# A change to a kernel

A Trainium2 kernel in raw Bass. Each change is traced through the code before it is run; then its result is given, and at the end why.

## The inputs

From the reference program:

~~~python
D_MODEL = 1024
BATCH = 1
SEQ = 512
DEPTH = 1
A_HEADS = 8
A_KV_HEADS = 2
A_HEAD_DIM = 64
WINDOW = 128
BLOCK = 128
N_BUCKETS = 32
MAX_DISTANCE = 128
B_HEADS = 4
B_KEY_DIM = 64
B_VAL_DIM = 128
B_RANK = 16
GATE_TAU = 16.0
CHUNK = 64
N_GROUPS = 4
EXPERTS_PER_GROUP = 8
TOP_K = 2
D_EXPERT = 256
EPS = 1e-6
NEG_INF = -1e30
IN_SPLITS = (
    A_HEADS * A_HEAD_DIM,
    A_KV_HEADS * A_HEAD_DIM,
    A_KV_HEADS * A_HEAD_DIM,
    B_HEADS * B_KEY_DIM,
    B_HEADS * B_KEY_DIM,
    B_HEADS * B_VAL_DIM,
    B_HEADS * B_VAL_DIM,
    B_RANK,
    D_MODEL,
    D_MODEL,
)
IN_WIDTH = sum(IN_SPLITS)
kernel_name = "hybrid_swa_gla_hier_moe_encoder"
_drawn_inputs = setup_inputs
def setup_inputs(seed: int = 0) -> dict:
    key = jax.random.key(seed)
    ks = jax.random.split(key, 22)
    f32 = jnp.float32
    def nrm(k, shape, scale):
        return jax.random.normal(k, shape, f32) * scale
    bk = B_HEADS * B_KEY_DIM
    return {
        "x": nrm(ks[0], (BATCH, SEQ, D_MODEL), 1.0),
        "w_in": nrm(ks[1], (DEPTH, D_MODEL, IN_WIDTH), D_MODEL ** -0.5),
        "rel_bias": nrm(ks[2], (N_BUCKETS, A_HEADS), 0.5),
        "attn_sink": nrm(ks[3], (DEPTH, A_HEADS), 0.5),
        "gla_wr_fwd": nrm(ks[4], (DEPTH, B_RANK, bk), B_RANK ** -0.5),
        "gla_br_fwd": nrm(ks[5], (DEPTH, bk), 0.1),
        "gla_wr_bwd": nrm(ks[6], (DEPTH, B_RANK, bk), B_RANK ** -0.5),
        "gla_br_bwd": nrm(ks[7], (DEPTH, bk), 0.1),
        "gla_norm": 1.0 + nrm(ks[8], (DEPTH, B_VAL_DIM), 0.01),
        "w_branch_a": nrm(ks[9], (DEPTH, A_HEADS * A_HEAD_DIM, D_MODEL), (A_HEADS * A_HEAD_DIM) ** -0.5),
        "w_branch_b": nrm(ks[10], (DEPTH, B_HEADS * B_VAL_DIM, D_MODEL), (B_HEADS * B_VAL_DIM) ** -0.5),
        "w_out": nrm(ks[11], (DEPTH, D_MODEL, D_MODEL), D_MODEL ** -0.5),
        "norm_mix": 1.0 + nrm(ks[12], (DEPTH, D_MODEL), 0.01),
        "norm_ffn": 1.0 + nrm(ks[13], (DEPTH, D_MODEL), 0.01),
        "router_group_w": nrm(ks[14], (DEPTH, D_MODEL, N_GROUPS), D_MODEL ** -0.5),
        "router_group_b": nrm(ks[15], (DEPTH, N_GROUPS), 0.01),
        "router_expert_w": nrm(ks[16], (DEPTH, D_MODEL, N_GROUPS * EXPERTS_PER_GROUP), D_MODEL ** -0.5),
        "router_expert_b": nrm(ks[17], (DEPTH, N_GROUPS * EXPERTS_PER_GROUP), 0.01),
        "expert_w_gate": nrm(ks[18], (DEPTH, N_GROUPS, EXPERTS_PER_GROUP, D_MODEL, D_EXPERT), D_MODEL ** -0.5),
        "expert_w_up": nrm(ks[19], (DEPTH, N_GROUPS, EXPERTS_PER_GROUP, D_MODEL, D_EXPERT), D_MODEL ** -0.5),
        "expert_w_down": nrm(ks[20], (DEPTH, N_GROUPS, EXPERTS_PER_GROUP, D_EXPERT, D_MODEL), D_EXPERT ** -0.5),
        "norm_final": 1.0 + nrm(ks[21], (D_MODEL,), 0.01),
    }
def setup_inputs(seed=0):
    import zlib
    import numpy as np
    out = dict(_drawn_inputs(seed))
    spreads = {}
    factors = {'attn_sink': 28.272,
     'gla_br_bwd': 2.861,
     'gla_norm': 17.917,
     'router_group_b': 44.267,
     'router_expert_b': 14.642,
     'norm_final': 30.056,
     'rel_bias': 2.855,
     'norm_ffn': 4.923}
    for name, (base, spread) in spreads.items():
        noise = np.random.default_rng([zlib.crc32(name.encode()), seed]).standard_normal(out[name].shape)
        drawn = base * np.exp(spread * noise) if base else spread * noise
        out[name] = __import__('jax').numpy.asarray(drawn.astype(out[name].dtype))
    for name, factor in factors.items():
        out[name] = (out[name] * factor).astype(out[name].dtype)
    return out
~~~

## The kernel

This version passes the check below. Parts that the changes do not touch are left out, as marked.

~~~python
import math
from contextlib import ExitStack
import numpy as np
import concourse.bass as bass
from concourse import mybir
F32 = mybir.dt.float32
F32R = mybir.dt.float32r
BF16 = mybir.dt.bfloat16
I32 = mybir.dt.int32
U32 = mybir.dt.uint32
ALU = mybir.AluOpType
ACT = mybir.ActivationFunctionType
AX = mybir.AxisListType.X
P = 128
SEQ = 512
D = 1024
NT = SEQ // P
KC = D // P
# ... lines 19 to 38 left out
GW = TOKW // NGRP
GATE_A, GATE_B = TOK0 + TOKW, TOK0 + TOKW + D
SLOTS = 64
PAIRS = EXPERTS // 2
LAST = PAIRS - 2
ROUNDS = SEQ // SLOTS
NOWHERE = 2 * SEQ * 2
_at = 0
CONST = {}
# ... lines 48 to 89 left out
def hybrid_encoder(nc, x, w_in, rel_bias, attn_sink, wr_f, br_f, wr_b, br_b, gla_norm, w_a, w_b, w_out,
# ... lines 91 to 96 left out
    with ctx:
# ... lines 98 to 101 left out
        def place_at(at, name, width, dt=F32):
            with ExitStack() as gap:
                if at:
                    gap.enter_context(nc.sbuf_tensor(f"below_{name}", [P, at], F32))
                return gap.enter_context(nc.sbuf_tensor(name, [P, width], dt))
# ... lines 107 to 111 left out
        K = {n: cst[:, a:b] for n, (a, b) in CONST.items()}
# ... lines 113 to 127 left out
        place = sb("place", [P, 2 * NT])
        by_pair = sb("by_pair", [P, 2 * NT, PAIRS], F32R)[:, :, :]
        pi = sb("pi", [P, 5, 2 * NT], I32)
        UNIT = float(2 ** 23)
        pf = sb("pf", [P, 2, 2 * NT])
        wts = sb("wts", [P, 2, NT])
        ztab, gtab = sb("ztab", [P, P], I32), sb("gtab", [P, P], I32)
# ... lines 135 to 167 left out
        JOBW = KC * GW
# ... lines 169 to 215 left out
        hnT = v3(place_at(0, "hnT", KC * 512), 512)
        TURNED = ((0, 1), (2, 3), (4, 5), (3, 5))
        hot = place_at(D, "hot", 2 * NT * P, F32R)[:, :].rearrange("p (k n) -> p k n", k=2 * NT)
        SMALL = XL
# ... lines 220 to 230 left out
        both_halves = place_at(YA + 2 * WSLOT + D + SEQ, "both_halves", NG + EXPERTS)
# ... lines 232 to 245 left out
        EXTRA = (7, 8, 9, 4, 5, 6)
# ... lines 247 to 259 left out
        assert all(arrived[LAST - 1, m_] == 128 for m_ in range(3)) and (LAST - 1) % 4 == 1
        xg_in, xg_extra, xg_last = (place_at(a_, n_, D)[:, :] for a_, n_ in
                                    ((XL + D, "xg"), (MG, "xg_extra"), (YA + WSLOT + (NT - 1) * 2 * D, "xg_last")))
# ... lines 263 to 268 stand in the diff
        gfin = place_at(YA + WSLOT + NT * 2 * D, "gfin", D)[:, :]
        junk3 = place_at(YA + WSLOT + NT * 2 * D + D, "squares3", D)
        ylast = [[place_at(MG + (2 * i_ + j_) * D, f"ylast{i_}{j_}", D, F32R)[:, :] for j_ in range(2)] for i_ in range(2)]
        spare = YA + WSLOT + NT * 2 * D + 2 * D
        owner = v3(place_at(spare, "owner", 2 * SEQ, F32R), SEQ)
        two_rows = place_at(spare + 2 * SEQ, "two_rows", P // 2)[:, :]
        assert spare + 2 * SEQ + P // 2 <= YA + 2 * WSLOT
# ... lines 276 to 280 left out
        TABLE, WEIGHTS = slice(256, 384), slice(384, 512)
        wtab = place_at(SMALL + 768 + 4 * NT, "slot_weights", P)[:, :]
        dealt = place_at(SMALL + 768 + 4 * NT, "dealt_slots", P)[:, :]
        lastw = place_at(SMALL + 768 + 4 * NT + P, "last_tokens", 3 + 2 * NT)
        tokf, rel4, wcol = lastw[:, 0:2], v3(lastw[:, 2:2 + 2 * NT], NT), lastw[:, 2 + 2 * NT:3 + 2 * NT]
        bank = [ctx.enter_context(nc.psum_tensor(f"bank{i}", [P, 512], F32)) for i in range(4)]
        mid_rows = ctx.enter_context(nc.psum_tensor("mid_rows", [P, D], F32))
# ... lines 288 to 293 left out
        names = """ident_in const_in norm_in onehot_in small_in rows_in0 rows_in1 rows_in2 rows_in3 v_out toep_in res_in gain_in
# ... lines 295 to 301 left out
            hT_done hnT_outA hnT_outD rl_done lt_out rl_out rexp_in rexp_done selb_done cb_done rank_done hot_done first_done cnt_done tabs_done act_done
# ... lines 303 to 328 left out
        def job_view(w, J):
            n = {"q": 256, "k": P, "tok": GW}[jobs[J][0]]
            at = (J % 2) * JOBW
# ... lines 332 to 362 left out
        def weights(n, m, e, a, b):
            at = ring[EXTRA[2 * m + e] if n is None else place_of[n, m, e]]
# ... lines 365 to 395 left out
        def _(sp):
# ... lines 397 to 413 left out
            def load_first(cs, sem):
                at = TOK0 + GW * jobs[0][1]
                sp.dma_start(raw1_view(cs.start // 4)[:, cs.start % 4:(cs.stop - 1) % 4 + 1, :],
                             w_rows[:, cs, at:at + GW]).then_inc(sem, 16)
            load_rows(0)
            sp.dma_start(K["ident"], c_mat[:, IDENT:IDENT + P]).then_inc(s["ident_in"], 16)
# ... lines 420 to 425 left out
            for k in range(2, 2 * len(jobs)):
# ... lines 427 to 441 left out
                else:
                    at = K0 if what[0] == "k" else TOK0 + GW * what[1]
                    n = P if what[0] == "k" else GW
                    sp.dma_start(dst, w_rows[:, cs, at:at + n]).then_inc(raw1_in[k % RAWS], 16)
            def load_unit(u):
# ... lines 447 to 450 left out
                if kind == "gate":
                    at = (GATE_A, GATE_B)[side] + P * j
                    sp.dma_start(dst.rearrange("p (c n) -> p c n", c=KC), w_rows[:, :, at:at + P]).then_inc(to, 16)
# ... lines 454 to 522 left out
            sp.wait_ge(s["rl_done"], 4)
            load_part(21)
            sp.wait_ge(s["rl_done"], 6)
# ... lines 526 to 531 stand in the diff
            load_part(22)
            def used(m, n):
                sp.wait_ge(s[("g_done", "u2_done", "dn_done")[m]], (n + 2, n + 1, 2 * (n + 1))[m])
# ... lines 535 to 575 left out
        def _(pool):
# ... lines 577 to 580 left out
            def inverse_root(dst, sums, n):
                nc.gpsimd.tensor_scalar(dst, sums, 1.0 / n, EPS, ALU.mult, ALU.add).then_inc(s["mean_done"], 1)
# ... lines 583 to 613 left out
            pool.wait_ge(s["hT_done"], 2 * NT)
            nc.gpsimd.memset(xg_in, 0.0).then_inc(s["zeroed"], 1)
            pool.wait_ge(s["zeroed"], 8)
            def gather(t, n, k, prev, to=None):
# ... lines 618 to 624 stand in the diff
                                        bounds_check=SEQ - 1, oob_is_err=False).then_inc(s[f"gathered{k}"], 16)
            def scatter(t, n, k):
                pool.wait_ge(s["y_outA"], n + 2)
                nc.gpsimd.tensor_copy(zcol[:, k:k + 1], ztab[:, bass.ds(t, 1)]).then_inc(s["zcol_done"], 1)
                pool.wait_ge(s["y_outD"], n + 2)
                pool.sem_inc(s["pool_step"], 1)
                pool.wait_ge(s["zcol_done"], n + 1)
                pool.sem_inc(s["pool_step"], 1)
                pool.indirect_dma_start(out=z_dram, out_offset=bass.IndirectOffsetOnAxis(ap=zcol[:, k:k + 1], axis=0),
                                        in_=y_sb, in_offset=None,
                                        bounds_check=2 * SEQ - 1, oob_is_err=False).then_inc(s[f"scattered{k}"], 16)
            def first_gather(k):
                pool.indirect_dma_start(out=xg[k], out_offset=None, in_=hn_dram,
                                        in_offset=bass.IndirectOffsetOnAxis(ap=gtab[:, k:k + 1], axis=0),
# ... lines 639 to 645 stand in the diff
                    gather(n + 2, n + 2, n % 2, True)
                else:
                    pool.wait_ge(s["dn_done"], 2 * (LAST - 1))
# ... lines 649 to 655 left out
            with pool.If(again > 0):
                pool.wait_ge(s["tabs_done"], 3)
                pool.sem_inc(s["pool_step"], 1)
                done = pool.alloc_register("pool_pairs_done")
                pool.reg_mov(done, 0)
                with pool.Fori(0, ROUNDS - 1) as r:
                    with pool.Fori(0, PAIRS) as j:
                        act_ = pool.value_load(acti[0:1, bass.ds(PAIRS * r + j, 1)], min_val=0, max_val=1)
                        with pool.If(act_ > 0):
                            dv = pool.snap(done, min_val=0, max_val=P)
                            n = LAST + dv
                            pool.wait_ge(s["xt_done"], 2 * n)
                            pool.sem_inc(s["pool_step"], 1)
# ... lines 669 to 671 left out
                            pool.sem_inc(s["pool_step"], 1)
                            pool.reg_add(done, done, 1)
            pool.sem_inc(s["moe_done"], 1)
# ... lines 675 to 678 left out
        def _(pe):
            mm = nc.tensor.matmul
            def tr(out_, in_):
                n = in_.shape[0]
                return nc.tensor.transpose(out_, in_, K["ident"][0:n, 0:n])
# ... lines 684 to 689 left out
            def turn_x(t):
                pe.wait_ge(s["xn_done"], t + 1)
                if t == NT - 1:
                    pe.wait_ge(s["xl_done"], 2)
                for c in range(KC):
                    if t == 2 and c == 4:
                        pe.wait_ge(s["gcol_done"], 1)
                    ins = tr(bank[XB[t][c // 4]][:, (c % 4) * P:(c % 4 + 1) * P], x_in[:, t, c * P:(c + 1) * P])
                    if c % 4 == 3:
                        ins.then_inc(s["xT_done"], 1)
# ... lines 700 to 707 left out
            tr(bank[KC - 1][:, 0:KC], g8).then_inc(s["gc_done"], 1)
# ... lines 709 to 757 left out
            mm(bank[5][0:HEADS, :], relb, onehot, start=True, stop=True).then_inc(s["v_done"], 1)
# ... lines 759 to 772 left out
            def logits(i):
# ... lines 774 to 784 left out
                qs, ks = slice(b * P, (b + 1) * P), slice(kb[0] * P, (kb[-1] + 1) * P)
                mm(out_, q2[:, h, qs], kh[:, kv, ks], start=True, stop=False)
                mm(out_, q2[:, h, qs], kl[:, kv, ks], start=False, stop=True).then_inc(s["lg_done"], 1)
# ... lines 788 to 852 left out
            def low_rank(b):
# ... lines 854 to 857 left out
                mm(bank[ZB[b]][:, :], rT[0:96, b * P:(b + 1) * P], wr3[0:96, :], start=True, stop=True).then_inc(s["z_done"], 1)
            def whole_decay(b):
                pe.wait_ge(s["la_done"], NT + 2)
                for h in range(GH):
                    at = (h * NT + b) * 2
# ... lines 863 to 907 left out
            def outputs(b):
# ... lines 909 to 916 left out
                for h in range(GH):
# ... lines 918 to 920 left out
                    ins = mm(o[:, cols], qdT[:, h, b * P:(b + 1) * P], st[:, b, cols], start=False, stop=True,
                             skip_group_check=True)
# ... lines 923 to 953 left out
            def keep_busy(n):
                for _ in range(n):
                    mm(bank[0][:, :], onesb[:, :], cst[:, IDENT:IDENT + 256].bitcast(BF16), start=True, stop=True, skip_group_check=True)
            def project(k, c):
                ts, ns = slice((k // 2) * P, (k // 2 + 1) * P), slice((k % 2) * 512, (k % 2 + 1) * 512)
# ... lines 959 to 976 left out
                project(k, KC - 2)
                project(k, KC - 1).then_inc(s["wo_done"], 1)
# ... lines 979 to 992 stand in the diff
                    ins = mm(bank[LT_BANK[t0]][at:at + NG + EXPERTS, ts], rw[:, c, :], hnT[:, c, ts],
                             start=(c < 2), stop=(c >= KC - 2), skip_group_check=True)
                ins.then_inc(s["rl_done"], 1)
            def token_major(t0, t1, n):
# ... lines 997 to 999 left out
                for t in range(t0, t1):
                    ins = mm(bank[1 if t < 2 else 3][:, t * (NG + EXPERTS):(t + 1) * (NG + EXPERTS)], turned_lg[0:BOTH, t * P:(t + 1) * P],
# ... lines 1002 to 1013 left out
            mm(bank[5][:, 0:NT * EXPERTS], onesb[0:1, :], pair_base.unsqueeze(1).to_broadcast([1, NT, EXPERTS]),
               start=True, stop=False, skip_group_check=True)
            mm(bank[5][:, 0:NT * EXPERTS], onesb[0:1, :], unit_base[:, 0:1].to_broadcast([1, NT * EXPERTS]),
               start=False, stop=False, skip_group_check=True)
            keep_busy(22)
            pe.wait_ge(s["selb_done"], 1)
            for t in range(NT):
                for u in range(t + 1):
                    ins = mm(bank[5][:, t * EXPERTS:(t + 1) * EXPERTS], (beforeb if u == t else onesb)[:, :], selb[:, u, :],
                             start=False, stop=(u == t), skip_group_check=True)
            ins.then_inc(s["rank_done"], 1)
            for u in range(NT):
# ... lines 1026 to 1057 stand in the diff
                for c in range(KC):
                    ins = tr(bank[c // 4][:, (c % 4) * P:(c % 4 + 1) * P], xv[:, c, :])
                    if c % 4 == 3:
                        ins.then_inc(s["xt_done"], 1)
# ... lines 1062 to 1071 stand in the diff
                    if c == KC - 1 or (halved and c == KC // 2 - 1):
                        ins.then_inc(s[("g_done", "u2_done")[m]], 1)
            def turn_h(n):
                pe.wait_ge(s["h_done"], n + 1)
                hv = h_sb.rearrange("p (q j) -> p j q", j=2)
                for j in range(2):
                    ins = tr(bank[3][:, j * P:(j + 1) * P], hv[:, j, :])
                ins.then_inc(s["ht_done"], 1)
            def down(n, own, k, loads):
# ... lines 1081 to 1084 left out
                for f in range(2):
                    for j in range(2):
                        for e in range(2):
                            ins = mm(bank[4 + f][e * SLOTS:(e + 1) * SLOTS, :], hT[:, j, e * SLOTS:(e + 1) * SLOTS],
                                     down_rows(own, e, j, f), start=(j == 0), stop=(j == 1), skip_group_check=True)
# ... lines 1090 to 1096 stand in the diff
                if n + 1 < LAST:
                    turn_x(n + 1, (n + 1) % 2, (n + 1) // 2 + 1)
                turn_h(n)
# ... lines 1100 to 1106 left out
            with pe.If(again > 0):
# ... lines 1108 to 1110 left out
                with pe.Fori(0, ROUNDS - 1) as r:
                    with pe.Fori(0, PAIRS) as j:
                        act_ = pe.value_load(acti[0:1, bass.ds(PAIRS * r + j, 1)], min_val=0, max_val=1)
                        with pe.If(act_ > 0):
                            dv = pe.snap(done, min_val=0, max_val=P)
                            n = LAST + dv
                            turn_x(n, 2, dv + 1)
# ... lines 1118 to 1122 left out
            def last_turn(i):
                k = (LAST + i) % 2
                pe.wait_ge(s[f"gathered{k}"], 16 * ((LAST + i) // 2 + 1))
                xv = (xg_in, xg_last)[i].rearrange("p (q c) -> p c q", c=KC)
                for c in range(KC):
                    ins = tr(bank[c // 4][:, (c % 4) * P:(c % 4 + 1) * P], xv[:, c, :])
# ... lines 1129 to 1210 left out
        def _(act):
# ... lines 1212 to 1222 left out
            def first_high(q):
                act.wait_ge((raw1_in[0], raw1_in[1], None, s["second_in"])[q], 16)
                raw, h, _ = first_piece(q)
                A(h, raw, ACT.Copy).then_inc(s["hi_done"], 1)
# ... lines 1227 to 1232 left out
            def split_high(k):
                J = k // 2
# ... lines 1235 to 1242 left out
            def queries(g):
                for v in range(2):
                    rows = slice(v * DH, (v + 1) * DH)
                    A(q2[rows, v * GRP + g, :], bank[g][rows, :], ACT.Copy, scale=DH ** -0.5).then_inc(s["q_hi"], 1)
            def tok_evac(n):
                g, t = TOK_ORDER[n // NT], n % NT
                act.wait_ge(s["tokp_done"], n + 1)
                A(tok[:, t, g * GW:(g + 1) * GW], bank[5 + n % 2][:, 0:GW], ACT.Copy).then_inc(s["tok_out"], 1)
            squares_x(0)
            act.wait_ge(s["gc_done"], 1)
            A(gcol[:], bank[KC - 1][:, 0:KC], ACT.Copy).then_inc(s["gcol_done"], 1)
# ... lines 1254 to 1277 left out
            for v in range(2):
                for o in (v, 1 - v):
                    A(kh[o * DH:(o + 1) * DH, v, :], bank[4][v * DH:(v + 1) * DH, :], ACT.Copy).then_inc(s["k_hi"], 1)
# ... lines 1281 to 1302 left out
            def pT_evac(i):
# ... lines 1304 to 1307 left out
                A(pT[:, i // GRP % 2, 0:nk, (i % GRP) * P:(i % GRP + 1) * P],
                  bank[2 + i % 2][:, 0:nk * P].rearrange("p (k n) -> p k n", k=nk), ACT.Copy).then_inc(s["ptT_out"], 1)
# ... lines 1310 to 1313 left out
            def split_high2(u):
# ... lines 1315 to 1317 left out
                A(wh2[:, u % 2, :], raw2[:, u % 2, :], ACT.Copy).then_inc(s["hi_done"], 1)
# ... lines 1319 to 1324 left out
            def rT_evac():
                act.wait_ge(s["rt_done"], 1)
                act.wait_ge(s["zeroed"], 5)
                for at in (0, 64):
                    A(rT[at:at + RANK, :], bank[0][0:RANK, :], ACT.Copy).then_inc(s["lr_hi"], 1)
            def wr_high():
                act.wait_ge(s["zeroed"], 2)
                for at in (0, 32):
                    A(wr3[at:at + RANK + 1, :], wr, ACT.Copy).then_inc(s["lr_hi"], 1)
# ... lines 1334 to 1375 left out
            def qk_evac(b):
# ... lines 1377 to 1382 left out
                A(kiT[:, b % 2, :], bank[TB[1]][:, :], ACT.Copy).then_inc(s["kt_out"], 1)
# ... lines 1384 to 1397 left out
            def merged_high(j):
# ... lines 1399 to 1401 left out
                A(mgh[:, j, :], mg[:, j, :], ACT.Copy).then_inc(s["mh_done"], 1)
# ... lines 1403 to 1435 left out
            def turned_rows(t):
                act.wait_ge(s["hT_done"], 2 * t + 1)
                A(hnT[:, 0:4, t * P:(t + 1) * P], bank[TURNED[t][0]][:, :].rearrange("p (c n) -> p c n", c=4), ACT.Copy
                  ).then_inc(s["hnT_outA"], 1)
            def turned_logits(t0, t1, routed):
                act.wait_ge(s["rl_done"], routed)
                A(turned_lg[0:BOTH, t0 * P:t1 * P], bank[LT_BANK[t0]][0:BOTH, t0 * P:t1 * P], ACT.Copy).then_inc(s["lt_out"], 1)
            for t in range(3):
                row_squares(t)
# ... lines 1445 to 1450 stand in the diff
            turned_logits(2, 3, 3)
            turned_logits(3, 4, 4)
            act.wait_ge(s["rexp_in"], 1)
# ... lines 1454 to 1459 stand in the diff
            def silu(n):
                act.wait_ge(s["u2_done"], n + 1)
                A(h_silu, bank[2][:, 0:FE], ACT.Silu).then_inc(s["silu2_done"], 1)
            def y_evac(n, k, waits, weight):
# ... lines 1464 to 1466 left out
                A(y_sb[:, 0:512], bank[4][:, :], ACT.Copy, scale=weight).then_inc(s["y_outA"], 1)
            def act_body(n, k, waits, following=True):
                silu(n)
                if following:
                    x_evac(n + 1)
                if n == 0:
                    act.wait_ge(s["ws_out"], 1)
# ... lines 1474 to 1480 stand in the diff
            again = act.value_load(acti[0:1, (ROUNDS - 1) * PAIRS:(ROUNDS - 1) * PAIRS + 1], min_val=0, max_val=1)
            with act.If(again > 0):
                done = act.alloc_register("act_pairs_done")
                act.reg_mov(done, 0)
                with act.Fori(0, ROUNDS - 1) as r:
                    with act.Fori(0, PAIRS) as j:
                        act_ = act.value_load(acti[0:1, bass.ds(PAIRS * r + j, 1)], min_val=0, max_val=1)
                        with act.If(act_ > 0):
                            dv = act.snap(done, min_val=0, max_val=P)
                            n = LAST + dv
                            x_evac(n)
# ... lines 1492 to 1495 left out
            def last_x(i):
                act.wait_ge(s["lx_done"], 2 * i + 1)
                A(xgT[:, 0:4, :], bank[0][:, :].rearrange("p (c n) -> p c n", c=4), ACT.Copy).then_inc(s["lx_out"], 1)
# ... lines 1499 to 1501 left out
            def last_high(i):
                for f in range(2):
                    act.wait_ge(s["ldn_done"], 2 * i + f + 1)
                    A(ylast[i][0][:, f * 512:(f + 1) * 512], bank[4 + f][:, :], ACT.Copy, scale=wtab[:, LAST + i:LAST + i + 1]
# ... lines 1506 to 1513 left out
            for f in range(2):
                act.wait_ge(s["ly_lo"], 2 + f + 1)
                A(mid_rows[:, f * 512:(f + 1) * 512], x2[:, 2, f * 512:(f + 1) * 512], ACT.Copy).then_inc(s["mid_in"], 1)
            for t in range(NT):
# ... lines 1518 to 1524 left out
                A(rstd3[:, t:t + 1], ss3[:, t:t + 1], ACT.Copy, scale=1.0 / D, bias=EPS).then_inc(s["ssA_done"], 1)
        @block.vector
        def _(dve):
# ... lines 1528 to 1533 left out
            def link(ins):
                dve.wait_ge(s["dve_step"], step(ins))
            def bc(ap, n):
                return ap.unsqueeze(len(ap.shape)).to_broadcast(list(ap.shape) + [n])
# ... lines 1538 to 1587 left out
            V.tensor_tensor(vrow, bank[5][0:HEADS, :], maskrow, ALU.add).then_inc(s["vrow_done"], 1)
# ... lines 1589 to 1603 left out
            V.tensor_copy(beforeb[:], K["before"]).then_inc(s["cb_done"], 1)
            V.tensor_copy(onesb[:], K["ones"]).then_inc(s["cb_done"], 1)
            V.tensor_copy(pair_base, K["e512"][0:1, :]).then_inc(s["cb_done"], 1)
            V.memset(unit_base, UNIT).then_inc(s["cb_done"], 1)
            queries(2)
            queries(3)
            def maxima(i):
                b, h = items[i]
                kb = key_blocks(b)
                n, at = P * len(kb), P * (kb[0] - b + 1)
# ... lines 1614 to 1621 left out
                V.tensor_tensor_reduce(s_sb[:, i % 2, 0:n], bank[i % 2][:, 0:n], bias[:, h, band], 1.0,
                                       sink[:, h:h + 1], ALU.add, ALU.max, mx[:, i % 2:i % 2 + 1]).then_inc(s["mx_done"], 1)
# ... lines 1624 to 1721 left out
            def state_backward(n):
# ... lines 1723 to 1728 left out
                if n == 1:
                    dve.sem_inc(s["st_done"], 1)
# ... lines 1731 to 1752 left out
            def merge(side, jj):
# ... lines 1754 to 1759 left out
                if side == 1:
                    for j in (2 * jj, 2 * jj + 1):
                        dve.wait_ge(s["mul_done"], KC + j + 1)
                        V.tensor_tensor(mg[:, j, :], mg[:, j, :], sigB[j % 2][:, :], ALU.add).then_inc(s["merged"], 1)
# ... lines 1764 to 1800 left out
            def residual(t):
                if t == 0:
                    dve.wait_ge(s["res_in"], 16 * NT)
                for n in range(2):
                    k = 2 * t + n
                    dve.wait_ge(s["wo_done"], k + 1)
                    cols = slice(n * 512, (n + 1) * 512)
                    V.tensor_tensor(x2[:, t, cols] if t < NT - 1 else bank[k][:, :], x2[:, t, cols], bank[k][:, :], ALU.add
# ... lines 1809 to 1815 left out
            def router_in(t):
                dve.wait_ge(s["hT_done"], 2 * t + 2)
                V.tensor_copy(hnT[:, 4:8, t * P:(t + 1) * P], bank[TURNED[t][1]][:, :].rearrange("p (c n) -> p c n", c=4)
                              ).then_inc(s["hnT_outD"], 1)
            def router_out(t0, t1, turned):
                dve.wait_ge(s["rl_done"], turned)
                V.tensor_tensor(lg[:, t0:t1, :], bank[1 + t0][:, t0 * (NG + EXPERTS):t1 * (NG + EXPERTS)].rearrange(
                    "p (t n) -> p t n", n=NG + EXPERTS), rb[:].unsqueeze(1).to_broadcast([P, t1 - t0, NG + EXPERTS]), ALU.add
# ... lines 1824 to 1826 left out
            normed(0)
            residual(2)
            normed(1)
# ... lines 1830 to 1836 stand in the diff
            router_out(0, 2, 2)
            router_out(2, 4, 6)
# ... lines 1839 to 1847 left out
            keys4 = K["key4"].unsqueeze(1).to_broadcast([P, NT, NG])
            keys8 = K["key8"].unsqueeze(1).unsqueeze(1).to_broadcast([P, NT, NG, NE])
# ... lines 1850 to 1854 left out
            g_ = step(V.tensor_tensor(g_hot, g_lg, bc(gmax, NG), ALU.is_equal))
            after(e_)
            e_ = step(V.tensor_tensor(one1, e_lg, bc(v1, NE), ALU.is_equal))
# ... lines 1858 to 1866 left out
            g_ = step(V.tensor_tensor(g_hot, g_hot, bc(gkey, NG), ALU.is_equal))
            after(e_)
            e_ = step(V.tensor_tensor(one1, one1, bc(ekey, NE), ALU.is_equal))
            V.tensor_tensor(shifted, g_lg, bc(gmax, NG), ALU.subtract).then_inc(s["rexp_in"], 1)
            after(e_)
            e_ = step(V.scalar_tensor_tensor(out=second, in0=one1, scalar=-3e38, in1=e_lg, op0=ALU.mult, op1=ALU.add))
            after(e_)
            e_ = step(V.tensor_reduce(v2, second, AX, ALU.max))
            step(V.tensor_tensor(one1, one1, bc(g_hot, NE), ALU.mult))
            after(e_)
            e_ = step(V.tensor_tensor(one2, second, bc(v2, NE), ALU.is_equal))
# ... lines 1878 to 1885 left out
            V.tensor_reduce(ex, gap, AX, ALU.add).then_inc(s["rexp_in"], 1)
            after(e_)
# ... lines 1888 to 1904 stand in the diff
            u_ = step(V.tensor_tensor(pi[:, 1, :], pi[:, 1, :], pi[:, 4, :], ALU.bitwise_xor))
            after(l_)
            l_ = step(V.tensor_tensor(by_pair, K["iota"][:, 0:PAIRS].unsqueeze(1).to_broadcast([P, 2 * NT, PAIRS]),
# ... lines 1908 to 1913 stand in the diff
            after(u_)
            for w in range(2):
# ... lines 1916 to 1924 stand in the diff
                              K["iota"].rearrange("p (x l e) -> p x e l", l=4, e=8)).then_inc(s["tabs_done"], 1)
                dve.wait_ge(s["tabs_done"], 1)
                for w in range(2):
                    ks = slice(w * NT, (w + 1) * NT)
                    V.tensor_tensor(hot2[:, ks, :], dealt2.unsqueeze(1).to_broadcast([P, NT, P]), bc(pf[:, 0, ks], P),
                                    ALU.is_equal).then_inc(s["hot_done"], NT)
# ... lines 1931 to 1937 stand in the diff
                for k in range(2 * NT):
                    V.tensor_scalar(weights_at[:, k, :], K["iota"], pf[:, 1, k:k + 1],
                                    wts[:, k // NT, k % NT:k % NT + 1], ALU.is_equal, ALU.mult).then_inc(s["hot_done"], 1)
# ... lines 1941 to 1946 stand in the diff
            def hidden(n):
                dve.wait_ge(s["silu2_done"], n + 1)
# ... lines 1949 to 1957 left out
            def dve_body(n, k, waits, following=True):
                hidden(n)
                if following:
                    x_evac(n + 1)
                h_evac(n)
                if n == 0:
                    dve.wait_ge(s["ws_done"], 1)
                    V.tensor_copy(wtab[:, 0:PAIRS], bank[3][:, WEIGHTS][:, 0:PAIRS]).then_inc(s["ws_out"], 1)
# ... lines 1966 to 1972 stand in the diff
            link(V.tensor_scalar(w1, ex, 1.0, None, ALU.add))
            link(V.tensor_tensor(w1, w1, gsum, ALU.mult))
            link(V.reciprocal(wts[:, 0, :], w1))
            link(V.tensor_tensor(wts[:, 1, :], wts[:, 0, :], ex, ALU.mult))
            link(V.tensor_tensor(by_weight, K["iota"][:, 0:PAIRS].unsqueeze(1).to_broadcast([P, 2 * NT, PAIRS]),
                                      bc(pf[:, 1, :], PAIRS), ALU.is_equal))
            V.tensor_tensor(by_weight, by_weight, bc(wts[:].rearrange("p w t -> p (w t)"), PAIRS), ALU.mult).then_inc(s["hot_done"], 1)
            dve.wait_ge(s["cnt_done"], 1)
            link(V.tensor_copy(cnt[:, 0:EXPERTS], bank[4][0:1, P:P + EXPERTS]))
            evenodd = cnt[:, 0:EXPERTS].rearrange("p (j e) -> p e j", e=2)
            link(V.tensor_tensor(cnt[:, EXPERTS:], evenodd[:, 0, :], evenodd[:, 1, :], ALU.max))
            nr = (ROUNDS - 1) * PAIRS
            link(V.tensor_tensor(actf[:, 0:nr].rearrange("p (r j) -> p r j", j=PAIRS),
                                 cnt[:, EXPERTS:].unsqueeze(1).to_broadcast([1, ROUNDS - 1, PAIRS]),
                                 K["thr"][0:1, :].rearrange("p (r j) -> p r j", j=PAIRS), ALU.is_gt))
            link(V.tensor_reduce(actf[:, nr:nr + 1], actf[:, 0:nr], AX, ALU.max))
# ... lines 1989 to 1992 left out
            with dve.If(again > 0):
# ... lines 1994 to 1996 left out
                with dve.Fori(0, ROUNDS - 1) as r:
                    with dve.Fori(0, PAIRS) as j:
                        act_ = dve.value_load(acti[0:1, bass.ds(PAIRS * r + j, 1)], min_val=0, max_val=1)
                        with dve.If(act_ > 0):
                            dv = dve.snap(done, min_val=0, max_val=P)
                            n = LAST + dv
                            x_evac(n)
# ... lines 2004 to 2009 left out
            def last_x(i):
                dve.wait_ge(s["lx_done"], 2 * i + 2)
                V.tensor_copy(xgT[:, 4:8, :], bank[1][:, :].rearrange("p (c n) -> p c n", c=4)).then_inc(s["lx_out"], 1)
            def last_owner(i):
                for tt in range(NT):
                    V.tensor_scalar(owner[:, i, tt * P:(tt + 1) * P], K["iota"], rel4[:, i, tt:tt + 1], None, ALU.is_equal
                                    ).then_inc(s["ltab_done"], 1)
# ... lines 2017 to 2027 left out
            def accumulate(n, t, f, at):
                cols = slice(f * 512, (f + 1) * 512)
                dve.wait_ge(s["comb_done"], n)
                V.tensor_tensor(x2[:, t, cols], x2[:, t, cols], bank[at][:, :], ALU.add).then_inc(s["f_acc"], 1)
# ... lines 2032 to 2037 left out
            V.tensor_reduce(two_rows, K["ident"].rearrange("p (c w) -> p c w", w=2), AX, ALU.add).then_inc(s["ltab_done"], 1)
# ... lines 2039 to 2095 left out
~~~

## The check

Each version is built for the chip and then run in the instruction-level simulator with its race detector on. The run must end, and the outputs must be finite and agree with the reference within bounds. A version can fail by a data race, a semaphore race, a deadlock, NaN or inf, wrong values, a read of memory that it has not written, or a refusal by the build. The simulator fills memory that was never written with NaN and refuses most reads of bytes that still belong to an earlier tile. The race detector takes semaphore waits and drains, with what follows from them, as order. Queue order serves between TensorE's matmuls and transposes, except in the row-tile case below; on another engine it does not order a compute instruction's write after an earlier compute instruction's read, whatever the distance. It also counts as data races, when nothing orders them, two engines on one PSUM bank and 32-partition quadrant, reads included; two matmuls from different row tiles of one tiling mode into one bank and quadrant; and two Pool instructions in which different Q7 cores both read or both write the same 16 partitions, the cores being counted from each operand's start partition. A wait on an engine's compute instruction covers its earlier compute instructions. Most reads of SBUF or PSUM bytes last written under another tensor's name are refused, padding included.

## Change 1, to the kernel above

~~~diff
--- before.py
+++ after.py
@@ -263,6 +263,7 @@
         xg = [xg_in, xg_in, xg_extra]
         xgT = v3(place_at(0, "xgT", D), P)
         y_sb = place_at(D, "y", D)[:, :]
+        first_slots = place_at(0, "first_slots", P)[:, :]
         h_silu, h_sb = place_at(SMALL, "h_silu", FE)[:, :], place_at(SMALL + FE, "h_sb", FE)[:, :]
         hT = v3(place_at(SMALL + 2 * FE, "hT", 2 * P), P)
         zt = place_at(YA + WSLOT, "zt", NT * 2 * D)[:, :].rearrange("p (t w n) -> p t w n", t=NT, w=2)
@@ -526,6 +527,7 @@
             load_part(19)
             sp.wait_ge(s["hn_out"], 16 * (ZERO_PIECES + NT))
             sp.wait_ge(s["hT_done"], 2 * NT)
+            sp.wait_ge(s["pool_step"], 1)
             load_part(20)
             sp.wait_ge(s["x2_done"], 2 * NT)
             sp.wait_ge(s["gathered0"], 16)
@@ -618,7 +620,7 @@
                 if prev:
                     pool.wait_ge(s["xt_done"], 2 * n)
                 nc.gpsimd.tensor_copy(gcolm[:, k:k + 1], gtab[:, bass.ds(t, 1)]).then_inc(s["gcolm_done"], 1)
-                pool.wait_ge(s["gcolm_done"], n)
+                pool.wait_ge(s["gcolm_done"], n + 1)
                 pool.sem_inc(s["pool_step"], 1)
                 pool.indirect_dma_start(out=xg[k] if to is None else to, out_offset=None, in_=hn_dram,
                                         in_offset=bass.IndirectOffsetOnAxis(ap=gcolm[:, k:k + 1], axis=0),
@@ -639,7 +641,9 @@
                                         bounds_check=SEQ - 1, oob_is_err=False).then_inc(s[f"gathered{k}"], 16)
             pool.wait_ge(s["gcolm_done"], 1)
             first_gather(0)
+            pool.sem_inc(s["pool_step"], 1)
             pool.wait_ge(s["xt_done"], 2)
+            pool.wait_ge(s["gcolm_done"], 2)
             first_gather(1)
             for n in range(LAST):
                 if n + 2 < PAIRS - 1:
@@ -979,14 +983,16 @@
             def turn_hn(t):
                 pe.wait_ge(s["hn_done"], t + 1)
                 for c in range(KC):
-                    if t == NT - 1 and c % 4 == 0:
-                        pe.wait_ge(s["hnT_outD"], 2 + c // 4)
+                    if t == NT - 1 and c == 0:
+                        pe.wait_ge(s["hnT_outA"], 3)
+                    if t == NT - 1 and c == 4:
+                        pe.wait_ge(s["hnT_outD"], 2)
                     ins = tr(bank[TURNED[t][c // 4]][:, (c % 4) * P:(c % 4 + 1) * P], hn_st[:, t, c * P:(c + 1) * P])
                     if c % 4 == 3:
                         ins.then_inc(s["hT_done"], 1)
             def route(t0, t1):
-                pe.wait_ge(s["hnT_outA"], t1)
-                pe.wait_ge(s["hnT_outD"], t1)
+                pe.wait_ge(s["hnT_outA"], t1 + 1)
+                pe.wait_ge(s["hnT_outD"], t1 - 1)
                 ts = slice(t0 * P, t1 * P)
                 for c in range(KC):
                     at = (c % 2) * HALF
@@ -1026,32 +1032,48 @@
                 ins = mm(bank[4][0:1, P:P + EXPERTS], onesb[:, 0:1], selb[:, u, :], start=(u == 0), stop=(u == NT - 1),
                          skip_group_check=True)
             ins.then_inc(s["cnt_done"], 1)
-            keep_busy(11)
+            keep_busy(6)
             pe.wait_ge(s["rl_out"], 2)
             for k in range(2 * NT):
                 pe.wait_ge(s["hot_done"], k + 1)
+                ins = mm(bank[3][:, TABLE][:, 0:1], hot[:, k, :].bitcast(F32), by_pair[:, k, 0:1].bitcast(F32), start=(k == 0),
+                         stop=(k == 2 * NT - 1), skip_group_check=True)
+            ins.then_inc(s["first_done"], 1)
+            keep_busy(8)
+            for k in range(2 * NT):
+                pe.wait_ge(s["hot_done"], 2 * NT + k + 1)
                 ins = mm(bank[3][:, TABLE][:, 0:PAIRS], hot[:, k, :], by_pair[:, k, :], start=(k == 0), stop=(k == 2 * NT - 1),
                          skip_group_check=True)
             ins.then_inc(s["first_done"], 1)
-            keep_busy(17)
+            keep_busy(5)
             def slot_weights():
                 pe.wait_ge(s["hTs_done"], 1)
-                pe.wait_ge(s["hot_done"], 2 * NT + 1)
+                pe.wait_ge(s["hot_done"], 4 * NT + 1)
                 for k in range(2 * NT):
                     ins_ = mm(bank[3][:, WEIGHTS][:, 0:PAIRS], hot[:, k, :].bitcast(F32), by_weight[:, k, :], start=(k == 0),
                               stop=(k == 2 * NT - 1), skip_group_check=True)
                 ins_.then_inc(s["ws_done"], 1)
             def later_tables():
-                pe.wait_ge(s["hot_done"], 6 * NT + 1)
+                pe.wait_ge(s["hot_done"], 8 * NT + 1)
                 for k in range(2 * NT):
                     ins_ = mm(bank[3][:, TABLE], hot2[:, k, :], tokens_at[:, k, :], start=(k == 0), stop=(k == 2 * NT - 1),
                               skip_group_check=True)
                 ins_.then_inc(s["first_done"], 1)
-                pe.wait_ge(s["hot_done"], 8 * NT + 1)
+                pe.wait_ge(s["hot_done"], 10 * NT + 1)
                 for k in range(2 * NT):
                     ins_ = mm(bank[3][:, WEIGHTS], hot2[:, k, :].bitcast(F32), weights_at[:, k, :], start=(k == 0),
                               stop=(k == 2 * NT - 1), skip_group_check=True)
                 ins_.then_inc(s["ws_done"], 1)
+            def turn_first():
+                pe.wait_ge(s["gathered0"], 16)
+                xv = xg[0].rearrange("p (q c) -> p c q", c=KC)
+                for c in range(KC):
+                    at = bank[(0, 1, 5, 5)[c // 2]][:, (c % 2 + (2 if c >= 6 else 0)) * P:]
+                    ins = tr(at[:, 0:P], xv[:, c, :])
+                    if c == 1:
+                        ins.then_inc(s["first_done"], 1)
+                    if c % 4 == 3:
+                        ins.then_inc(s["xt_done"], 1)
             def turn_x(n, k, loads):
                 pe.wait_ge(s[f"gathered{k}"], 16 * loads)
                 xv = xg[k].rearrange("p (q c) -> p c q", c=KC)
@@ -1062,10 +1084,12 @@
             def gate_or_up(n, m, own, k, loads, halved=False):
                 pe.wait_ge(m_in[k][m], loads(m))
                 for c in range(KC):
-                    if m == 0 and c == 0:
-                        pe.wait_ge(s["xgt_outA"], n + 1)
-                    if m == 0 and c == KC // 2:
-                        pe.wait_ge(s["xgt_outD"], n + 1)
+                    if m == 0 and c % 2 == 0 and halved:
+                        pe.wait_ge(s[("xgt_outA", "xgt_outD")[c // 2 % 2]], c // 4 + 1)
+                    if m == 0 and c == 0 and not halved:
+                        pe.wait_ge(s["xgt_outA"], n + 2)
+                    if m == 0 and c == KC // 2 and not halved:
+                        pe.wait_ge(s["xgt_outD"], n + 2)
                     for e in range(2):
                         ins = mm(bank[2][e * SLOTS:(e + 1) * SLOTS, m * FE:(m + 1) * FE], xgT[:, c, e * SLOTS:(e + 1) * SLOTS],
                                  weights(own, m, e, c * FE, (c + 1) * FE), start=(c == 0), stop=(c == KC - 1), skip_group_check=True)
@@ -1090,7 +1114,7 @@
                     ins.then_inc(s["dn_done"], 1)
             def weights_of(n):
                 return n, n % 4, lambda m: arrived[n, m]
-            turn_x(0, 0, 1)
+            turn_first()
             gate_or_up(0, 0, *weights_of(0), halved=True)
             for n in range(LAST):
                 gate_or_up(n, 1, *weights_of(n))
@@ -1445,6 +1469,8 @@
             turned_rows(0)
             row_squares(3)
             turned_rows(1)
+            act.wait_ge(s["hT_done"], 4)
+            A(hnT[:, 4:8, P:2 * P], bank[TURNED[1][1]][:, :].rearrange("p (c n) -> p c n", c=4), ACT.Copy).then_inc(s["hnT_outA"], 1)
             turned_rows(2)
             turned_logits(0, 2, 1)
             turned_rows(3)
@@ -1454,6 +1480,11 @@
             A(group_exp, group_exp, ACT.Exp).then_inc(s["rexp_done"], 1)
             act.wait_ge(s["rexp_in"], 2)
             A(rs[:, 6, :], rs[:, 6, :], ACT.Exp).then_inc(s["rexp_done"], 1)
+            def first_x():
+                act.wait_ge(s["first_done"], 3)
+                A(xgT[:, 0:2, :], bank[0][:, 0:2 * P].rearrange("p (c n) -> p c n", c=2), ACT.Copy).then_inc(s["xgt_outA"], 1)
+                act.wait_ge(s["xt_done"], 2)
+                A(xgT[:, 4:6, :], bank[5][:, 0:2 * P].rearrange("p (c n) -> p c n", c=2), ACT.Copy).then_inc(s["xgt_outA"], 1)
             def x_evac(n):
                 act.wait_ge(s["xt_done"], 2 * n + 1)
                 A(xgT[:, 0:4, :], bank[0][:, :].rearrange("p (c n) -> p c n", c=4), ACT.Copy).then_inc(s["xgt_outA"], 1)
@@ -1474,7 +1505,7 @@
                 y_evac(n, k, waits, wtab[:, n:n + 1])
             act.wait_ge(s["first_done"], 1)
             act.sem_inc(s["y_outA"], 1)
-            x_evac(0)
+            first_x()
             for n in range(LAST):
                 act_body(n, (n + 1) % 2, (n + 1) // 2 if n >= 1 else None, following=(n < LAST - 1))
             act.wait_ge(s["act_done"], 1)
@@ -1830,7 +1861,6 @@
             residual(3)
             normed(2)
             router_in(0)
-            router_in(1)
             normed(3)
             router_in(2)
             router_in(3)
@@ -1888,17 +1918,27 @@
             link(V.tensor_tensor(one2, one2, bc(ekey, NE), ALU.is_equal))
             link(V.tensor_tensor(one2, one2, bc(g_hot, NE), ALU.mult))
             V.tensor_tensor(selb[:], sel[:, 0], sel[:, 1], ALU.add).then_inc(s["selb_done"], 1)
-            V.tensor_copy(dealt.rearrange("p (x e l) -> p x e l", l=4, e=8),
-                          K["iota"].rearrange("p (x l e) -> p x e l", l=4, e=8))
+            for e in range(2):
+                V.tensor_scalar(first_slots[:, e * SLOTS:(e + 1) * SLOTS].rearrange("p (x e l) -> p x e l", l=4, e=8),
+                                K["iota"][:, e * SLOTS:(e + 1) * SLOTS].rearrange("p (x l e) -> p x e l", l=4, e=8),
+                                UNIT + e * (SEQ - SLOTS), None, ALU.add)
+            V.tensor_copy(by_pair[:, :, 0:1], K["tokval"].unsqueeze(2))
             dve.wait_ge(s["rank_done"], 1)
             link(V.tensor_tensor(sel[:], sel[:], bank[5][:, 0:NT * EXPERTS].rearrange("p (t e) -> p t e", t=NT).unsqueeze(1)
                                  .to_broadcast([P, 2, NT, EXPERTS]), ALU.mult))
             link(V.tensor_reduce(place[:].rearrange("p (k t) -> p k t", k=2), sel[:], AX, ALU.add))
+            for w in range(2):
+                ks = slice(w * NT, (w + 1) * NT)
+                V.tensor_tensor(hot[:, ks, :], first_slots.unsqueeze(1).to_broadcast([P, NT, P]), bc(place[:, ks], P),
+                                ALU.is_equal).then_inc(s["hot_done"], NT)
             number = place[:].bitcast(I32)
             V.tensor_scalar(pi[:, 2, :], number, 3, SLOTS, ALU.logical_shift_right, ALU.bitwise_and)
             V.tensor_scalar(pi[:, 4, :], number, 10, PAIRS - 1, ALU.logical_shift_right, ALU.bitwise_and)
             V.tensor_scalar(pi[:, 1, :], number, SLOTS - 1, None, ALU.bitwise_and)
             link(V.tensor_scalar(pi[:, 3, :], number, 2, (ROUNDS - 1) * PAIRS, ALU.logical_shift_right, ALU.bitwise_and))
+            dve.wait_ge(s["first_done"], 1)
+            link(V.tensor_scalar(ztab[:, 0:1], bank[3][:, TABLE][:, 0:1], float(NOWHERE), None, ALU.add))
+            V.tensor_scalar(gtab[:, 0:1], ztab[:, 0:1], 1, None, ALU.logical_shift_right).then_inc(s["gcolm_done"], 1)
             u_ = step(V.tensor_tensor(pi[:, 1, :], pi[:, 1, :], pi[:, 2, :], ALU.bitwise_or))
             l_ = step(V.tensor_tensor(pf[:, 1, :], pi[:, 3, :], pi[:, 4, :], ALU.add))
             after(u_)
@@ -1908,6 +1948,8 @@
                                       bc(pf[:, 1, :], PAIRS), ALU.is_equal))
             after(u_)
             u_ = step(V.tensor_copy(pf[:, 0, :], pi[:, 1, :]))
+            link(V.tensor_copy(dealt.rearrange("p (x e l) -> p x e l", l=4, e=8),
+                               K["iota"].rearrange("p (x l e) -> p x e l", l=4, e=8)))
             dve.wait_ge(s["wo_done"], 2 * NT)
             after(l_)
             V.tensor_tensor(by_pair, by_pair, bc(K["tokval"], PAIRS), ALU.mult)
@@ -1916,9 +1958,9 @@
                 ks = slice(w * NT, (w + 1) * NT)
                 V.tensor_tensor(hot[:, ks, :], dealt.unsqueeze(1).to_broadcast([P, NT, P]), bc(pf[:, 0, ks], P),
                                 ALU.is_equal).then_inc(s["hot_done"], NT)
-            dve.wait_ge(s["first_done"], 1)
-            link(V.tensor_scalar(ztab[:, 0:PAIRS], bank[3][:, TABLE][:, 0:PAIRS], float(NOWHERE), None, ALU.add))
-            V.tensor_scalar(gtab[:, 0:PAIRS], ztab[:, 0:PAIRS], 1, None, ALU.logical_shift_right).then_inc(s["gcolm_done"], 1)
+            dve.wait_ge(s["first_done"], 2)
+            link(V.tensor_scalar(ztab[:, 1:PAIRS], bank[3][:, TABLE][:, 1:PAIRS], float(NOWHERE), None, ALU.add))
+            V.tensor_scalar(gtab[:, 1:PAIRS], ztab[:, 1:PAIRS], 1, None, ALU.logical_shift_right).then_inc(s["gcolm_done"], 1)
             def later_tables():
                 later = slice(PAIRS, P)
                 V.tensor_copy(dealt2.rearrange("p (x e l) -> p x e l", l=4, e=8),
@@ -1931,7 +1973,7 @@
                 for k in range(2 * NT):
                     V.tensor_scalar(tokens_at[:, k, :], K["iota"], pf[:, 1, k:k + 1], K["tokval"][:, k:k + 1],
                                     ALU.is_equal, ALU.mult).then_inc(s["hot_done"], 1)
-                dve.wait_ge(s["first_done"], 2)
+                dve.wait_ge(s["first_done"], 4)
                 V.tensor_scalar(ztab[:, later], bank[3][:, TABLE][:, later], float(NOWHERE), None, ALU.add).then_inc(s["tabs_done"], 1)
                 dve.wait_ge(s["tabs_done"], 2)
                 V.tensor_scalar(gtab[:, later], ztab[:, later], 1, None, ALU.logical_shift_right).then_inc(s["tabs_done"], 1)
@@ -1941,6 +1983,11 @@
                 dve.wait_ge(s["ws_done"], 2)
                 V.tensor_copy(wtab[:, later], bank[3][:, WEIGHTS][:, later]).then_inc(s["ws_out"], 1)
                 dve.wait_ge(s["ws_out"], 2)
+            def first_x():
+                dve.wait_ge(s["xt_done"], 1)
+                V.tensor_copy(xgT[:, 2:4, :], bank[1][:, 0:2 * P].rearrange("p (c n) -> p c n", c=2)).then_inc(s["xgt_outD"], 1)
+                dve.wait_ge(s["xt_done"], 2)
+                V.tensor_copy(xgT[:, 6:8, :], bank[5][:, 2 * P:].rearrange("p (c n) -> p c n", c=2)).then_inc(s["xgt_outD"], 1)
             def x_evac(n):
                 dve.wait_ge(s["xt_done"], 2 * n + 2)
                 V.tensor_copy(xgT[:, 4:8, :], bank[1][:, :].rearrange("p (c n) -> p c n", c=4)).then_inc(s["xgt_outD"], 1)
@@ -1966,7 +2013,7 @@
                     dve.wait_ge(s["ws_out"], 1)
                 y_evac(n, k, waits, wtab[:, n:n + 1])
             dve.sem_inc(s["y_outD"], 1)
-            x_evac(0)
+            first_x()
             dve.wait_ge(s["rexp_done"], 1)
             link(V.tensor_reduce(gsum, shifted, AX, ALU.add))
             dve.wait_ge(s["rexp_done"], 2)
~~~

### Trace

1. The hunks, in order.
   - `first_slots` is a new name at offset 0, width P, over the start of `xgT` and `hnT`.
   - SP waits for `pool_step` 1 before `load_part(20)`.
   - `gather` waits for `gcolm_done` n + 1. Pool increments `pool_step` after `first_gather(0)` and waits for `gcolm_done` 2 before `first_gather(1)`.
   - `turn_hn` and `route` get new counts on `hnT_outA` and `hnT_outD`.
   - PE makes table column 0 first, then the full table in `bank[3]`. The `hot_done` thresholds move by 8.
   - `turn_first` transposes into banks 0, 1, 5, 5. The `gate_or_up` waits change.
   - ACT evacuates the second half of token block 1 and gains `first_x`. DVE drops `router_in(1)`.
   - DVE writes `first_slots`, `by_pair` column 0 and an early `hot`, computes `ztab`/`gtab` column 0 and then columns 1 on, writes `dealt` later, and gains its own `first_x`.

2. `first_slots`: do its bytes have live readers when written? They are `hnT` chunk 0, read by the `route` matmuls. DVE has passed `router_out(2, 4, 6)`, the second of two calls that wait on `rl_done`, so the route reads are over. The read into `hot` comes after the `link` on `sel`, which covers the earlier write. ACT writes `xgT` here only after `first_done` 3, which PE posts after its `hot_done` waits, and these cover DVE's reads. This closes.

3. Values of the early match. `place` is 2^23 + 512·expert + rank. For e = 0 the slots hold 2^23 + 0..63. For e = 1 they hold 2^23 + 448 + 64..127 = 2^23 + 512..575. All are below 2^24, so they are exact in fp32. The x/e/l order within each 64 is that of `dealt`. Rank 64 of expert 0 gives 2^23 + 64, which matches nothing. Column 0 is therefore pair 0, round 0, as the full table would give it.

4. `by_pair` column 0 is written by DVE before `hot`, and PE's `hot_done` 1 covers it. Its full rewrite comes after `dve.wait_ge(s["first_done"], 1)`, so PE has read the old column by then.

5. `hot_done`: the early pass gives 4 and 8, the full pass 12 and 16, and `by_weight` 17. PE waits k + 1, then 8 + k + 1, then 4·NT + 1 = 17. The later tables wait from 33 and 41, each 8 above before. The counts agree. The second `hot` write follows `first_done` 1, so PE has finished the first reads.

6. `bank[3]`: DVE reads column 256 after `first_done` 1. PE next touches bank 3 after `hot_done` 9, which DVE posts after that linked read. Meanwhile `keep_busy(8)` writes `bank[0]`. No collision arises in bank 3.

7. `gcolm_done`: DVE posts 1 and 2. Pool waits for 2 before `first_gather(1)`, then each `gather` from n = 2 posts 3 and waits for 3. The increments are ordered. Pool reads `gtab` column 0 while DVE writes columns 1 on, so the bytes are disjoint.

8. `hnT_outA` now runs block 0, block 1, extra, block 2, block 3, up to 5. `hnT_outD` runs blocks 0, 2, 3, up to 3. `route` with t1 = 2 waits for 3 and 1, with t1 = 3 for 4 and 2, with t1 = 4 for 5 and 3. For t = 3, `TURNED[3]` is (3, 5): bank 3 was last read by ACT's extra copy (A 3), and bank 5 by block 2 on DVE (D 2). Both waits match.

9. `xgt_outA` and `xgt_outD` reach 2 each from the first tile. The halved gate waits A 1, D 1, A 2, D 2 at c = 0, 2, 4, 6, which are the chunks that each copy wrote. For n = 1 the waits are 3 and 3, met by `x_evac(1)`. `first_done` goes 1, 2, 3 (in `turn_first`), 4 (later tables). These counts hold.

10. Bank placement in `turn_first`: c = 0, 1 go to bank 0 columns 0–255. c = 2, 3 go to bank 1 columns 0–255. c = 4, 5 go to bank 5 columns 0–255. c = 6, 7 go to bank 5 columns 256–511. `first_done` 3 comes after c = 1, `xt_done` 1 after c = 3, `xt_done` 2 after c = 7. ACT's bank 0 read meets PE in bank 1, and DVE's bank 1 read meets PE in bank 5, so those pairs are apart. The old `rank` contents of bank 5 were read by DVE before `hot_done` 1.

11. Who reads bank 5, and is that ordered? ACT runs `act.wait_ge(s["xt_done"], 2)` and then reads `bank[5][:, 0:2 * P]`. DVE runs `dve.wait_ge(s["xt_done"], 2)` and then reads `bank[5][:, 2 * P:]`. Both cover 128 partitions, hence all four quadrants, of one 512-column bank. The Trainium skill's PSUM page says that two engines on one bank and quadrant collide even when both read and even when their columns are disjoint. Does something else separate them? ACT's previous item is its bank 0 copy, posting `xgt_outA`. DVE's previous item is its bank 1 copy, posting `xgt_outD`. Neither engine waits for the other's semaphore inside `first_x`. Both are released by the same increment, so nothing orders the two reads. The old `x_evac(0)` gave ACT bank 0 and DVE bank 1, so this sharing is new.

12. Could an unseen line separate them? Both `first_x` bodies are printed in full, and the next cross-engine dependency, PE's gate matmul, comes after the copies. The definition of `bank[5]` is in left-out lines, but it is used as a 512-column fp32 region, one 2 KiB bank in size, and the two halves of it share that bank.

13. Weighing: values, counts and aliases hold where printed. The simultaneous ACT and DVE reads of bank 5 in all quadrants are unordered on every schedule and are met at the first tile. The expected first failure is a race report for a PSUM bank conflict there.

Verdict before the run: it fails with a data race (chance of passing: 4 in 100).

### Result

The version failed with a data race.

~~~text
PsumBankConflict: PSUM bank conflict (core 0): Activation READ(mid_rows) and the earlier DVE READ(mid_rows) both use PSUM bank 5, partitions 0-31, and nothing orders them: the earlier instruction is DVE instruction #483 and engine Activation is only synchronized with DVE instructions through #479.
Prior Instruction I-5953 : DVE TensorCopy wait:S[xt_done]>=2 out=[dt.float32@xgT_set+768:[[1024, 128], [1, 256]]] in=[dt.float32@mid_rows_set+768:[[1024, 128], [1, 256]]]  update:S[xgt_outD]++1
Current Instruction I-4857 : ACT Activation wait:S[xt_done]>=2 out=[dt.float32@xgT_set+512:[[1024, 128], [1, 256]]] in=[dt.float32@mid_rows_set+512:[[1024, 128], [1, 256]], 0, 1, 0] func=ActivationFunctionType.Copy  update:S[xgt_outA]++1
~~~

## Trying a fix

Step 11 found this fault: DVE `TensorCopy` I-5953, instruction #483, and ACT I-4857 read bank 5 through `mid_rows`, both on `xt_done` 2; ACT is synchronized with DVE only through #479. DVE's copy needs a wait for `xgt_outA` 2, which keeps `turn_first`'s bank placement.

~~~diff
--- before.py
+++ after.py
@@ -1988,4 +1988,5 @@
                 V.tensor_copy(xgT[:, 2:4, :], bank[1][:, 0:2 * P].rearrange("p (c n) -> p c n", c=2)).then_inc(s["xgt_outD"], 1)
                 dve.wait_ge(s["xt_done"], 2)
+                dve.wait_ge(s["xgt_outA"], 2)
                 V.tensor_copy(xgT[:, 6:8, :], bank[5][:, 2 * P:].rearrange("p (c n) -> p c n", c=2)).then_inc(s["xgt_outD"], 1)
             def x_evac(n):
~~~

`xgt_outA` reaches 2 only when ACT's bank 5 copy completes, so DVE's read follows it. ACT waits for nothing from DVE inside `first_x`, so no cycle forms, and the later ACT increments are ordered after the counted ones. No count or address moves, and PE's wait for `xgt_outD` 2 still guards the gate. The remaining risk is a hidden fault after this point, in left-out waits or in later reuse of banks. Chance of passing: 80 in 100.

The patched version passed the check.

The run confirms that ordering the two reads removes the report and that nothing later fails; the patched version was not run on a chip. The patch cures the fault: ACT's `bank[5]` copy now completes before DVE's starts. It gives up the overlap of these two copies and nothing else of the change. A wait by ACT for `xgt_outD` 2 before its `bank[5]` copy, in place of the added one, would order them too; both waits together would deadlock.

## Why change 1 failed

The deciding rule is the checker's: two engines may not be in one PSUM bank and 32-partition quadrant unordered, reads and disjoint columns included. Before the change, `x_evac(0)` kept ACT in `bank[0]` and DVE in `bank[1]`.

A chip would be harmed too if the reads overlap: the Trainium skill's PSUM page reports `PSUM_COLLISION` and mostly wrong data for a ScalarE read beside a VectorE read. This kernel on a chip: not run.

The trace in hindsight. The forecast was right. Steps 11 and 12 decided it, and both hold. Recounted, `hot_done` reaches 8, 16 and 17 with later thresholds 33 and 41, and the halved gate waits on A 1, D 1, A 2, D 2. Step 7's 3 is the count for n = 2 alone: the `gather` for n waits for n + 1. Step 8 leans on `route` calls that are left out, and step 12 on the left-out definition of `bank[5]`; the message settles the latter by placing both reads, through `mid_rows`, in PSUM bank 5. The patched version keeps the counts, the `first_slots` alias and the early table that steps 2 to 9 closed, which supports those closings in the simulator.

To carry over. When a change splits a PSUM evacuation between ScalarE and VectorE, check that the copies lie in different banks or quadrants, or that a chain of waits orders one after the other, since a shared wait does not order them and disjoint columns of one bank do not separate even two reads.
